# Retention branch of the mixer moved to feature-major layout: pre-centred values, group-norm variance by matmul, reciprocal square root on ScalarE, gates projected transposed

A Trainium2 kernel in Tile, reviewed for correctness before it was run.

## The reference

~~~python
import math
import jax, jax.numpy as jnp
from jax import lax
import numpy as np
D_MODEL = 1024
BATCH = 1
SEQ = 512
DEPTH = 2
HEAD_DIM = 64
ATTN_Q_HEADS = D_MODEL // (2 * HEAD_DIM)
ATTN_KV_HEADS = max(1, ATTN_Q_HEADS // 4)
RET_HEADS = D_MODEL // (2 * HEAD_DIM)
ATTN_WIDTH = ATTN_Q_HEADS * HEAD_DIM
KV_WIDTH = ATTN_KV_HEADS * HEAD_DIM
RET_WIDTH = RET_HEADS * HEAD_DIM
MIX_WIDTH = ATTN_WIDTH + RET_WIDTH
IN_SPLITS = (ATTN_WIDTH,
             ATTN_WIDTH + KV_WIDTH,
             ATTN_WIDTH + 2 * KV_WIDTH,
             ATTN_WIDTH + 2 * KV_WIDTH + RET_WIDTH,
             ATTN_WIDTH + 2 * KV_WIDTH + 2 * RET_WIDTH,
             ATTN_WIDTH + 2 * KV_WIDTH + 3 * RET_WIDTH)
IN_WIDTH = ATTN_WIDTH + 2 * KV_WIDTH + 4 * RET_WIDTH
WINDOW = 128
ATTN_BLOCK = 128
RET_CHUNK = 128
ROPE_THETA = 10000.0
RET_THETA = 10000.0
D_FF = ((8 * D_MODEL // 3 + 127) // 128) * 128
LN_EPS = 1e-5
GN_EPS = 1e-6
DEEPNORM_ALPHA = (2 * DEPTH) ** 0.25
DEEPNORM_BETA = (8 * DEPTH) ** -0.25
kernel_name = "hybrid_swa_sink_retention_macaron_deepnorm"
def layer_norm(x, g, b):
    xf = x.astype(jnp.float32)
    mu = jnp.mean(xf, axis=-1, keepdims=True)
    var = jnp.mean(jnp.square(xf - mu), axis=-1, keepdims=True)
    return ((xf - mu) * lax.rsqrt(var + LN_EPS)).astype(x.dtype) * g + b
def swiglu_ffn(x, w_gu, w_down):
    a, u = jnp.split(x @ w_gu, 2, axis=-1)
    return (jax.nn.silu(a) * u) @ w_down
def rope_tables(seq):
    pos = jnp.arange(seq, dtype=jnp.float32)
    inv_freq = ROPE_THETA ** (-jnp.arange(0, HEAD_DIM, 2, dtype=jnp.float32) / HEAD_DIM)
    ang = pos[:, None] * inv_freq[None, :]
    return jnp.cos(ang), jnp.sin(ang)
def retention_rotation_tables(seq):
    pos = jnp.arange(seq, dtype=jnp.float32)
    ang_freq = 1.0 / (RET_THETA ** jnp.linspace(0.0, 1.0, HEAD_DIM // 2, dtype=jnp.float32))
    ang = pos[:, None] * ang_freq[None, :]
    return jnp.cos(ang), jnp.sin(ang)
def apply_rope(x, cos, sin):
    c = cos[:, None, :].astype(x.dtype)
    s = sin[:, None, :].astype(x.dtype)
    x1, x2 = jnp.split(x, 2, axis=-1)
    return jnp.concatenate([x1 * c - x2 * s, x2 * c + x1 * s], axis=-1)
def apply_pair_rotation(x, cos, sin):
    c = cos[:, None, :].astype(x.dtype)
    s = sin[:, None, :].astype(x.dtype)
    xe = x[..., 0::2]
    xo = x[..., 1::2]
    return jnp.stack([xe * c - xo * s, xo * c + xe * s], axis=-1).reshape(x.shape)
def sliding_window_sink_attention(q, k, v, sinks):
    B, S, Hq, D = q.shape
    Hkv = k.shape[2]
    G = Hq // Hkv
    C = ATTN_BLOCK
    N = S // C
    qb = (q * (HEAD_DIM ** -0.5)).reshape(B, N, C, Hkv, G, D)
    def with_prev_block(t):
        tb = t.reshape(B, N, C, Hkv, D)
        prev = jnp.pad(tb, ((0, 0), (1, 0), (0, 0), (0, 0), (0, 0)))[:, :-1]
        return jnp.concatenate([prev, tb], axis=2)
    kk = with_prev_block(k)
    vv = with_prev_block(v)
    s = jnp.einsum('bnqhgd,bnkhd->bnhgqk', qb, kk).astype(jnp.float32)
    q_idx = jnp.arange(C)[:, None]
    k_rel = jnp.arange(2 * C)[None, :] - C
    rel = q_idx - k_rel
    band = (rel >= 0) & (rel < WINDOW)
    valid = (jnp.arange(N)[:, None] * C + k_rel) >= 0
    mask = band[None, :, :] & valid[:, None, :]
    s = jnp.where(mask[None, :, None, None, :, :], s, -jnp.inf)
    sink = sinks.astype(jnp.float32).reshape(Hkv, G)[None, None, :, :, None, None]
    m = jnp.maximum(jnp.max(s, axis=-1, keepdims=True), sink)
    p = jnp.exp(s - m)
    denom = jnp.sum(p, axis=-1, keepdims=True) + jnp.exp(sink - m)
    o = jnp.einsum('bnhgqk,bnkhd->bnqhgd', (p / denom).astype(v.dtype), vv)
    return o.reshape(B, S, Hq * D)
def multiscale_retention(q, k, v, gate):
    B, S, H, D = q.shape
    C = RET_CHUNK
    N = S // C
    log_gamma = jnp.log1p(-jnp.exp2(-5.0 - jnp.arange(H, dtype=jnp.float32)))
    idx = jnp.arange(C, dtype=jnp.float32)
    diff = idx[:, None] - idx[None, :]
    decay = jnp.where(diff[None] >= 0,
                      jnp.exp(jnp.maximum(diff, 0.0)[None] * log_gamma[:, None, None]), 0.0)
    w_k = jnp.exp((C - 1.0 - idx)[None, :] * log_gamma[:, None])
    w_q = jnp.exp((idx + 1.0)[None, :] * log_gamma[:, None])
    g_chunk = jnp.exp(C * log_gamma)
    qc = q.reshape(B, N, C, H, D)
    kc = k.reshape(B, N, C, H, D)
    vc = v.reshape(B, N, C, H, D)
    scores = jnp.einsum('bnihd,bnjhd->bnhij', qc, kc) * decay
    intra = jnp.einsum('bnhij,bnjhe->bnihe', scores, vc)
    kv = jnp.einsum('bnjhd,hj,bnjhe->bnhde', kc, w_k, vc)
    def step(state, kv_n):
        return state * g_chunk[None, :, None, None] + kv_n, state
    init = jnp.zeros((B, H, D, D), dtype=kv.dtype)
    _, states = lax.scan(step, init, jnp.moveaxis(kv, 1, 0))
    states = jnp.moveaxis(states, 0, 1)
    cross = jnp.einsum('bnihd,hi,bnhde->bnihe', qc, w_q, states)
    o = (intra + cross).reshape(B, S, H, D).astype(jnp.float32)
    mu = jnp.mean(o, axis=-1, keepdims=True)
    var = jnp.mean(jnp.square(o - mu), axis=-1, keepdims=True)
    o = ((o - mu) * lax.rsqrt(var + GN_EPS)).reshape(B, S, H * D).astype(gate.dtype)
    return jax.nn.silu(gate) * o
def hybrid_mixer(x, w_in, w_out, sinks, rope_cos, rope_sin, ret_cos, ret_sin):
    B, S, _ = x.shape
    h = x @ w_in
    qa, ka, va, qr, kr, vr, gr = jnp.split(h, IN_SPLITS, axis=-1)
    qa = apply_rope(qa.reshape(B, S, ATTN_Q_HEADS, HEAD_DIM), rope_cos, rope_sin)
    ka = apply_rope(ka.reshape(B, S, ATTN_KV_HEADS, HEAD_DIM), rope_cos, rope_sin)
    va = va.reshape(B, S, ATTN_KV_HEADS, HEAD_DIM)
    y_attn = sliding_window_sink_attention(qa, ka, va, sinks)
    qr = apply_pair_rotation(qr.reshape(B, S, RET_HEADS, HEAD_DIM), ret_cos, ret_sin)
    kr = apply_pair_rotation(kr.reshape(B, S, RET_HEADS, HEAD_DIM), ret_cos, ret_sin) * (HEAD_DIM ** -0.5)
    y_ret = multiscale_retention(qr, kr, vr.reshape(B, S, RET_HEADS, HEAD_DIM), gr)
    return jnp.concatenate([y_attn, y_ret], axis=-1) @ w_out
def setup_inputs(seed: int = 0) -> dict:
    key = jax.random.key(seed)
    ks = jax.random.split(key, 16)
    f32 = jnp.float32
    x = jax.random.normal(ks[0], (BATCH, SEQ, D_MODEL), f32)
    col_scale = jnp.concatenate([
        jnp.ones((ATTN_WIDTH + KV_WIDTH,), f32),
        jnp.full((KV_WIDTH,), DEEPNORM_BETA, f32),
        jnp.ones((2 * RET_WIDTH,), f32),
        jnp.full((RET_WIDTH,), DEEPNORM_BETA, f32),
        jnp.ones((RET_WIDTH,), f32)])
    w_in = jax.random.normal(ks[1], (DEPTH, D_MODEL, IN_WIDTH), f32) * (D_MODEL ** -0.5) * col_scale
    w_out = jax.random.normal(ks[2], (DEPTH, MIX_WIDTH, D_MODEL), f32) * (MIX_WIDTH ** -0.5) * DEEPNORM_BETA
    attn_sinks = 0.5 * jax.random.normal(ks[3], (DEPTH, ATTN_Q_HEADS), f32)
    ffn1_w_gu = jax.random.normal(ks[4], (DEPTH, D_MODEL, 2 * D_FF), f32) * (D_MODEL ** -0.5) * DEEPNORM_BETA
    ffn1_w_down = jax.random.normal(ks[5], (DEPTH, D_FF, D_MODEL), f32) * (D_FF ** -0.5) * DEEPNORM_BETA
    ffn2_w_gu = jax.random.normal(ks[6], (DEPTH, D_MODEL, 2 * D_FF), f32) * (D_MODEL ** -0.5) * DEEPNORM_BETA
    ffn2_w_down = jax.random.normal(ks[7], (DEPTH, D_FF, D_MODEL), f32) * (D_FF ** -0.5) * DEEPNORM_BETA
    ln1_g = 1.0 + 0.02 * jax.random.normal(ks[8], (DEPTH, D_MODEL), f32)
    ln1_b = 0.02 * jax.random.normal(ks[9], (DEPTH, D_MODEL), f32)
    ln2_g = 1.0 + 0.02 * jax.random.normal(ks[10], (DEPTH, D_MODEL), f32)
    ln2_b = 0.02 * jax.random.normal(ks[11], (DEPTH, D_MODEL), f32)
    ln3_g = 1.0 + 0.02 * jax.random.normal(ks[12], (DEPTH, D_MODEL), f32)
    ln3_b = 0.02 * jax.random.normal(ks[13], (DEPTH, D_MODEL), f32)
    return {"x": x, "w_in": w_in, "w_out": w_out, "attn_sinks": attn_sinks,
            "ffn1_w_gu": ffn1_w_gu, "ffn1_w_down": ffn1_w_down,
            "ffn2_w_gu": ffn2_w_gu, "ffn2_w_down": ffn2_w_down,
            "ln1_g": ln1_g, "ln1_b": ln1_b, "ln2_g": ln2_g, "ln2_b": ln2_b,
            "ln3_g": ln3_g, "ln3_b": ln3_b}
def reference(x, w_in, w_out, attn_sinks, ffn1_w_gu, ffn1_w_down, ffn2_w_gu, ffn2_w_down,
              ln1_g, ln1_b, ln2_g, ln2_b, ln3_g, ln3_b):
    S = x.shape[1]
    rope_cos, rope_sin = rope_tables(S)
    ret_cos, ret_sin = retention_rotation_tables(S)
    for l in range(DEPTH):
        x = layer_norm(DEEPNORM_ALPHA * x + 0.5 * swiglu_ffn(x, ffn1_w_gu[l], ffn1_w_down[l]),
                       ln1_g[l], ln1_b[l])
        x = layer_norm(DEEPNORM_ALPHA * x + hybrid_mixer(x, w_in[l], w_out[l], attn_sinks[l],
                                                         rope_cos, rope_sin, ret_cos, ret_sin),
                       ln2_g[l], ln2_b[l])
        x = layer_norm(DEEPNORM_ALPHA * x + 0.5 * swiglu_ffn(x, ffn2_w_gu[l], ffn2_w_down[l]),
                       ln3_g[l], ln3_b[l])
    return x
_drawn_inputs = setup_inputs
def setup_inputs(seed=0):
    import zlib
    import numpy as np
    out = dict(_drawn_inputs(seed))
    spreads = {}
    factors = {}
    for name, (base, spread) in spreads.items():
        noise = np.random.default_rng([zlib.crc32(name.encode()), seed]).standard_normal(out[name].shape)
        drawn = base * np.exp(spread * noise) if base else spread * noise
        out[name] = __import__('jax').numpy.asarray(drawn.astype(out[name].dtype))
    for name, factor in factors.items():
        out[name] = (out[name] * factor).astype(out[name].dtype)
    return out
~~~

## The kernel before

This version passed the check below.

Parts that the change does not touch are left out, as marked.

~~~python
import math
from contextlib import ExitStack
import concourse.bass as bass
from concourse import mybir
from concourse.masks import make_identity
F32 = mybir.dt.float32
F32R = mybir.dt.float32r
AF = mybir.ActivationFunctionType
ALU = mybir.AluOpType
AX = mybir.AxisListType
PSUM = bass.MemoryType.PSUM
DEPTH = 2
SEQ = 512
D = 1024
DFF = 2816
P = 128
KC = D // P
NFP = DFF // 256
NF = DFF // P
NT = SEQ // P
HD = 64
ALPHA = (2 * DEPTH) ** 0.25
LN_EPS = 1e-5
GN_EPS = 1e-6
SCALE = HD ** -0.5
TAIL = 2
FIRSTKEY = (0, 0)
GROUPS = 5
HALF = 2 * GROUPS
FIRST = 2 * HALF
PAIRS = [(m, min(4, HALF - m)) for m in range(0, HALF, 4)]
UBUFS = 6
AHEAD = 8
LOOK = 6
DELAY = (5, 5, 9, 9)
STEPS = ((4, 2, 2), (3, 2, 3), (3, 3, 2), (3, 2, 2))
QA, KA, VA, QR, KR, VR, GR = 0, 512, 640, 768, 1280, 1792, 2304
SYNC = mybir.DependencyInfo(mybir.DependencyClass.Sync, mybir.DependencyReason.DATA)
NOSYNC = mybir.DependencyInfo(mybir.DependencyClass.NoSync, mybir.DependencyReason.DATA)
class Weights:
    def __init__(self, T, items):
        self.T, self.items = T, items
        self.emitted = self.taken = self.out = 0
# ... lines 44 to 73 left out
    def take(self):
        self.out += 1
        return self.T.units()
    def get(self):
        self.pump()
        self.taken += 1
        return self.ready.pop(0)
    def done(self, n=1):
        self.out -= n
        self.pump()
class Trunk:
    def __init__(self, tc, ctx):
# ... lines 86 to 98 left out
        self.base = ctx.enter_context(tc.tile_pool(name="base", bufs=1))
        self.rawp = ctx.enter_context(tc.tile_pool(name="rawp", bufs=2))
        self.near = ctx.enter_context(tc.tile_pool(name="near", bufs=1))
        nc.gpsimd.memset(self.near.tile([P, 16], F32, name="apart"), 0.0)
        self.unit = ctx.enter_context(tc.tile_pool(name="unit", bufs=UBUFS))
        self.small = ctx.enter_context(tc.tile_pool(name="small", bufs=3))
        self.psum = ctx.enter_context(tc.tile_pool(name="psum", bufs=8, space=PSUM))
        nc.gpsimd.memset(self.small.tile([P, 8], F32, tag="behind", name="behind", bufs=1), 0.0)
        self.ident = self.base.tile([P, P], F32, name="ident")
        make_identity(nc, self.ident)
        self.mhalf = self.base.tile([P, 8], F32, name="mhalf")
        nc.vector.memset(self.mhalf, -0.5)
        self.stats = [self.base.tile([P, 2, 8], F32, name=f"st{i}") for i in range(3)]
        self.norms = 0
        self.xh = self.base.tile([P, KC, SEQ], F32R, name="xh")
        self.xl = self.base.tile([P, KC, SEQ], F32R, name="xl")
        self.Y = self.base.tile([P, NT, D], F32, name="Y")
    def spawn(self, gen, delay=0):
        task = [self.now + delay, gen]
        self.tasks.append(task)
# ... lines 119 to 126 left out
    def step(self):
        self.now += 1
        for task in list(self.tasks):
            while task in self.tasks and task[0] <= self.now:
                self.run(task)
    def finish(self, tasks):
        for task in tasks:
            while task in self.tasks:
# ... lines 135 to 138 left out
    def ps(self):
        return self.psum.tile([P, 512], F32, tag="ps", name=self.nm("ps"))
    def raw(self):
        return self.rawp.tile([P, 2048], F32, tag="raw", name=self.nm("raw"))
    def units(self, pool=None, tag="u", bufs=None):
        pool = pool or self.unit
        kw = {} if bufs is None else {"bufs": bufs}
        hi = pool.tile([P, 1024], F32R, tag=tag + "h", name=self.nm("uh"), **kw)
        lo = pool.tile([P, 1024], F32R, tag=tag + "l", name=self.nm("ul"), **kw)
        return hi, lo
    def split(self, hi, lo, src):
        a = self.nc.scalar.copy(hi, src)
        b = self.low = self.nc.vector.tensor_sub(lo, src, hi.bitcast(F32))
# ... lines 152 to 154 left out
    def fetch(self, dst, src):
        ins = self.nc.sync.dma_start(dst, src)
        if self.pace is not None:
            self.tc.add_manual_dep(ins.ins, self.pace.ins.name, SYNC, reason="the queues are for the sums first")
    def mm3(self, out, a, b, start, stop, **kw):
        (ah, al), (bh, bl) = a, b
        mm, keep = self.nc.tensor.matmul, self.tc.keep_in_program_order
# ... lines 162 to 164 left out
    def chain(self, ins, prev):
        if prev is not None:
            self.tc.add_manual_dep(ins.ins, prev.ins.name, NOSYNC, reason="bank order")
        return ins
    def cols_item(self, w, c0, key):
        def load():
            v = self.raw().rearrange("p (k c) -> p k c", k=KC)
# ... lines 172 to 193 left out
        return [(key, load, None, cut(c)) for c in range(2)]
    def pair_item(self, w, c0, key):
        load = self.cols_item(w, c0, key)[0][1]
        def cut(c):
# ... lines 198 to 204 left out
        return [(key, load, None, cut(c)) for c in range(2)]
    def heads_item(self, w, cp, key):
        def load():
            v = self.raw().rearrange("p (k v e) -> p k v e", k=KC, v=2)
# ... lines 209 to 218 left out
        return [(key, load, None, cut(c)) for c in range(2)]
    def wide_item(self, w, c0, kh, key):
        def load():
            v = self.raw().rearrange("p (k c) -> p k c", k=4)
# ... lines 223 to 230 left out
        return [(key, load, None, cut(j)) for j in range(2)]
    def rows_item(self, w, r0, key, pools, heads=False):
        def load():
            v = self.raw().rearrange("p (c n) -> p c n", c=2)
# ... lines 235 to 248 left out
    def seven_items(self, a, u):
# ... lines 250 to 259 left out
        def s12(q):
            def go(v, hi, lo):
                s = sums[q] = self.spool.tile([P, 4, KC // 2, P], F32, tag="S", name=self.nm("S"), bufs=2)
# ... lines 263 to 284 left out
        return [(ka, la, None, first), (ku, lu, None, first), (ka, la, None, s12(0)), (ku, lu, None, last),
                (ku, lu, None, s12(1)), (None, None, None, s34(0)), (None, None, None, s34(1))]
    def ffn_items(self, gu, down, key):
        items = []
        for fp in range(NFP):
# ... lines 290 to 299 left out
    def down_items(self, w, key, tail):
        R = {}
# ... lines 302 to 305 left out
        def begin(i, m, place, go):
            def f(*args):
# ... lines 308 to 310 left out
                R[i, m] = pool.tile([P, n, 512], F32, tag=tag, name=self.nm("R"), bufs=2)
# ... lines 312 to 329 left out
        def plain(m):
            k0, n = PAIRS[m]
            def load():
                v = self.raw()[:, : n * 512].rearrange("p (k c) -> p k c", k=n)
                self.nc.sync.dma_start(v, rows(1, 0, k0, n))
                return v
            def go(q):
                def f(v, hi, lo):
                    hv, lv = (t.rearrange("p (k c) -> p k c", k=2) for t in (hi, lo))
                    self.split(hv, lv, v[:, 2 * q : 2 * q + 2, :])
                    return hv, lv
                return f
            return [((key, "b", m), load, None, go(q)) for q in range(n // 2)]
        def hook(items, at, *args):
            items[at] = items[at][:3] + (begin(*args, items[at][3]),)
        p2 = [item for m in range(len(PAIRS)) for item in plain(m)]
        p1, p5, p6, p4 = product(0, (0, 1)), product(0, (1, 1)), product(0, (1, 0)), product(0)
# ... lines 347 to 353 left out
    def mix_items(self, w_in, w_out, key):
        items = self.cols_item(w_in, KA, (key, "kv"))
        for cp in range(2):
            items += self.heads_item(w_in, cp, (key, "q", cp))
        for kh in range(2):
            items += self.wide_item(w_in, VR, kh, (key, "vr", kh))
        for pp in range(2):
            k = self.pair_item(w_in, KR + pp * 256, (key, "kr", pp))
            q = self.pair_item(w_in, QR + pp * 256, (key, "qr", pp))
            items += k + q
        for kh in range(2):
            items += self.wide_item(w_in, GR, kh, (key, "gr", kh))
        for j in range(4):
            items += self.rows_item(w_out, j * 256, (key, "o", j), [self.out_units if j < 2 else None] * 2, j < 2)
        return items
    def proj(self, out, u, t0, t1):
        hv, lv = u
        for k in range(KC):
            self.mm3(out, (hv[:, k, :], lv[:, k, :]),
                     (self.xh[:, k, t0:t1], self.xl[:, k, t0:t1]), k == 0, k == KC - 1)
            if k == KC - 1 or (k == KC // 2 - 1 and t1 - t0 == SEQ):
                yield
    def lead(self, out, u, n):
        for _ in range(n):
            self.tc.keep_in_program_order(
                self.nc.tensor.matmul(out[:, :256], u[0][:, 0, :], u[0].rearrange("p k c -> p (k c)")[:, :256],
                                      start=True, stop=True, skip_group_check=True))
    def projs(self, *args):
        for _ in self.proj(*args):
            self.step()
    def proj_tok(self, out, us, t):
        ts = slice(t * P, (t + 1) * P)
        for k in range(KC):
            hv, lv = us[k // 2]
            self.mm3(out, (self.xh[:, k, ts], self.xl[:, k, ts]), (hv[:, k % 2, :], lv[:, k % 2, :]),
                     k == 0, k == KC - 1)
            if k % 4 == 3:
                self.step()
    def warm(self, n):
        b = self.ps()
        for _ in range(n):
            self.nc.tensor.matmul(b[:, :P], self.ident, self.ident, start=True, stop=True)
    def to_xT(self, src, t, c0, dst=None):
        nc = self.nc
        xh, xl = dst or (self.xh, self.xl)
        b = self.ps()
        for c in range(4):
            ins = nc.tensor.transpose(b[:, c * P : (c + 1) * P], src[:, c * P : (c + 1) * P], self.ident)
            if self.hard:
                self.tc.keep_in_program_order(ins)
# ... lines 404 to 418 left out
    def load_ln(self, pool, g, b, tag="ln", bufs=None):
        kw = {} if bufs is None else {"bufs": bufs}
        gb = pool.tile([P, 2, D], F32, tag=tag, name=self.nm("ln"), **kw)
# ... lines 422 to 424 left out
    def norm(self, t, halves, gb, out=None, delay=4, scale=(ALPHA, ALPHA)):
# ... lines 426 to 435 left out
        mv = self.small.tile([P, 3], F32, tag="mv", name=self.nm("mv"))
# ... lines 437 to 439 left out
        rs = self.small.tile([P, 1], F32, tag="rs", name=self.nm("rs"))
# ... lines 441 to 452 left out
    def ffn(self, g_, b, out=None):
        nc, tc, W = self.nc, self.tc, self.W
        with ExitStack() as ctx:
            hpool = ctx.enter_context(tc.tile_pool(name=self.nm("ffnh"), bufs=1))
            self.spool = ctx.enter_context(tc.tile_pool(name=self.nm("ffns"), bufs=1))
            gctx = ExitStack()
            gp = self.gpool = gctx.enter_context(tc.tile_pool(name=self.nm("ffng"), bufs=1))
            hT = hpool.tile([P, NF, SEQ], F32, name=self.nm("hT"))
            H = KC // 2
            Th = gp.tile([P, 4, H, 256], F32R, name=self.nm("Th"))
            Tl = gp.tile([P, 4, H, 256], F32R, name=self.nm("Tl"))
            x = hT[:, NF - KC :, :]
            B = [[x[:, i * H : (i + 1) * H, j * 256 : (j + 1) * 256] for j in range(2)] for i in range(2)]
            spare = hT[:, NF - KC - H : NF - KC, :256]
            def whole(i):
# ... lines 468 to 470 left out
                tc.add_manual_dep(ins.ins, self.powers[2 + i].ins.name, NOSYNC, reason="the norm first")
            def add(i, j):
                ks, ts = slice(i * H, (i + 1) * H), slice(j * 256, (j + 1) * 256)
                tc.keep_in_program_order(nc.vector.tensor_add(B[i][j], self.xh[:, ks, ts].bitcast(F32),
                                                              self.xl[:, ks, ts].bitcast(F32)))
            def sums_of_x():
# ... lines 477 to 489 left out
                yield 1
            def product(out, u, ui, b, new=True):
                for k in range(H):
                    self.mm3(out[:, :256], (u[0][:, ui * H + k, :], u[1][:, ui * H + k, :]),
# ... lines 494 to 499 left out
            def glu7(fp):
                A, B, C, Q = [], [], [], []
                for m in range(2):
                    A.append(self.ps())
                    B.append(self.ps())
                    Q.append(gp.tile([P, 3, 256], F32, tag="Q", name=self.nm("Q"), bufs=4))
# ... lines 506 to 526 left out
                for m in range(2):
                    u = W.get()
                    product(A[m], u, 0, T3, False)
                    R = gp.tile([P, 256], F32, tag="third", name=self.nm("third"), bufs=2)
# ... lines 531 to 538 left out
                s21 = gp.tile([P, 256], F32, tag="s21", name=self.nm("s21"), bufs=2)
# ... lines 540 to 548 left out
            def gate(f, a, u, t0, t1):
                sa = gp.tile([P, 768], F32, tag="Q", name=self.nm("Q"), bufs=4)
# ... lines 551 to 631 left out
            pool = self.fpool = ctx.enter_context(tc.tile_pool(name=self.nm("ffnd"), bufs=1))
            acc = [[self.ps() for _ in range(2)] for _ in range(NT)]
            calls = [0]
            def part(m, i, j):
                k0, n = PAIRS[m]
                f = j * HALF + k0
                return hT[:, f : f + n, i * 256 : (i + 1) * 256]
            def operand(src):
                calls[0] += 1
                k, h = ((4, 0), (0, 0), (0, 1), (4, 1))[calls[0] % 4 if out is not None or calls[0] < 20 else 2]
# ... lines 642 to 645 left out
            s1 = pool.tile([P, 4, 256], F32, tag="tlh", name=self.nm("s1"), bufs=TAIL)
            def after(ins, *ij):
                tc.add_manual_dep(ins.ins, self.lows[0, (ij,)].ins.name, NOSYNC, reason="splits first")
# ... lines 649 to 659 left out
            def operands():
# ... lines 661 to 673 left out
                room = pool.tile([P, 2, TAIL, 512], F32R, tag="hr", name=self.nm("hr"), bufs=2)
# ... lines 675 to 698 left out
            left, right = [acc[t][0] for t in (0, 1)], [acc[t][1] for t in (0, 1)]
            def into(banks, t0, q, scale, sign=ALU.add):
                for i, b_ in enumerate(banks):
                    y = self.Y[:, t0 + i, q * 512 : (q + 1) * 512]
# ... lines 703 to 709 left out
            for n, (banks, new, more) in enumerate((
# ... lines 711 to 722 left out
                for g in range(GROUPS):
                    u, h = take()
                    seventh(banks, u, h, new and g == 0)
                    if more and g == GROUPS - 1:
                        into(banks, *more)
                    W.done(2 if n == 0 and g == 1 else 1)
            us = [take() for _ in range(GROUPS)] if out is not None else []
            for t in range(2, NT):
                for u, h in us:
                    seventh(low, u, h, False, (t - 2,))
                tail(t)
            W.done(len(us))
    def big(self, shape, dt=F32):
        return self.mpool.tile(shape, dt, tag="t4k", name=self.nm("b"), bufs=8)
    def out_units(self):
        return self.big([P, 1024], F32R), self.big([P, 1024], F32R)
    def tmp(self, tag, bufs, dt=F32):
        return self.cpool.tile([P, 512], dt, tag=tag, name=self.nm(tag), bufs=bufs)
    def mixer(self, sinks, cst, g, b):
        nc, tc, W = self.nc, self.tc, self.W
        with ExitStack() as ctx:
            cp = self.cpool = ctx.enter_context(tc.tile_pool(name=self.nm("mixc"), bufs=1))
            pool = self.mpool = ctx.enter_context(tc.tile_pool(name=self.nm("mix"), bufs=1))
            self.c = {}
            c = self.c
            def const(name, tag=None):
                ap = cst[name]
                c[name] = cp.tile(list(ap.shape), F32, tag=tag or name, name=self.nm(name))
                nc.sync.dma_start(c[name], ap)
            const("ropeC", "cos")
            const("ropeS", "sin")
            for name in ("over", "under", "causal", "diag", "rsc"):
                const(name)
            sk = c["sk"] = cp.tile([P, 8], F32, name=self.nm("sk"))
            nc.sync.dma_start(sk, sinks.partition_broadcast(P))
            c["nsk"] = cp.tile([P, 8], F32, name=self.nm("nsk"))
            nc.vector.tensor_scalar_mul(c["nsk"], sk, -1.0)
            self.kT = [self.tmp("qk", 6, F32R) for _ in range(2)]
            vaT = self.tmp("rr", 10)
            va = self.va = cp.tile([P, NT, P], F32, name=self.nm("va"))
            self.qT = [[self.big([P, 2, SEQ], F32R) for _ in range(2)] for _ in range(2)]
            self.O = pool.tile([P, NT, 512], F32, name=self.nm("O"))
            yah = pool.tile([P, 4, SEQ], F32R, name=self.nm("yah"))
            yal = pool.tile([P, 4, SEQ], F32R, name=self.nm("yal"))
            self.ya = (yah, yal)
            vr = self.vr = pool.tile([P, NT, 512], F32, tag="vr", name=self.nm("vr"))
            def emit_T(kind, u, t0, t1):
                n = t1 - t0
                b_ = self.ps()
                self.projs(b_[:, :n], u, t0, t1)
                C, S = c["ropeC"][:, t0:t1], c["ropeS"][:, t0:t1]
                if kind == "v":
                    nc.scalar.copy(vaT[:, t0:t1], b_[:, :n])
                    return
                r_ = self.tmp("rr", 10)
                self.rotate(r_[:, :n], b_, C, S, n)
                if kind == "k":
                    hi, lo = (x[:, t0:t1] for x in self.kT)
                else:
                    hi, lo = (x[:, kind % 2, t0:t1] for x in self.qT[kind // 2])
                self.split(hi, lo, r_[:, :n])
            first = [(kind, W.get()) for kind in ("k", "v", 0, 1, 2)]
            self.finish(self.pend[:2])
            for kind, u in first:
                if kind in (1, 2):
                    self.finish([self.pend[1 + kind]])
                emit_T(kind, u, 0, 256)
            self.pend = []
            for kind, u in first:
                emit_T(kind, u, 256, SEQ)
                W.done()
            emit_T(3, W.get(), 0, SEQ)
            W.done()
            const("retC", "cos")
            const("retS", "sin")
            b_ = self.ps()
            for n in range(NT):
                nc.tensor.transpose(b_[:, n * P : (n + 1) * P], vaT[:, n * P : (n + 1) * P], self.ident)
            nc.scalar.copy(va, b_.rearrange("p (n c) -> p n c", n=NT))
            att, ret = [], []
            us = [W.get() for _ in range(4)]
            for t in range(NT):
                acc = self.ps()
                self.proj_tok(acc, us, t)
                if t == 0:
                    for n in range(NT):
                        att.append(self.spawn(self.attention(n), 5 * n))
                nc.scalar.copy(vr[:, t, :], acc)
            W.done(4)
            for pp in range(2):
                kq = [[None, None], [None, None]]
                for i in range(2):
                    for cc in range(2):
                        b_ = self.ps()
                        self.projs(b_, W.get(), 0, SEQ)
                        W.done()
                        dst = self.tmp("qk", 6)
                        self.rotate(dst, b_, c["retC"], c["retS"], SEQ)
                        kq[cc][i] = dst
                        if i:
                            p = pp * 2 + cc
                            ret.append(self.spawn(self.retention(p, kq[cc][1], kq[cc][0]), STEPS[p][0]))
            us = [W.get() for _ in range(4)]
            gates = []
            for t in range(NT):
                acc = self.ps()
                self.proj_tok(acc, us, t)
                sg = self.tmp("rr", 10)
                nc.scalar.activation(sg, acc, AF.Silu)
                gates.append(sg)
                if t == 2:
                    self.finish(att)
            W.done(4)
            def gated(t):
                nc.vector.tensor_mul(gates[t], gates[t], self.O[:, t, :])
                yield 1
                self.to_xT(gates[t], t, 0)
            wo = [W.get() for _ in range(8)]
            self.pend = []
            accs = {}
            def half(t, part):
                ts = slice(t * P, (t + 1) * P)
                if part == 0:
                    accs[t] = [self.ps() for _ in range(2)]
                yh, yl = (self.xh, self.xl) if part else self.ya
                for cc in range(4):
                    j = part * 4 + cc
                    for h in range(2):
                        hs = slice(h * 512, (h + 1) * 512)
                        self.mm3(accs[t][h], (yh[:, cc, ts], yl[:, cc, ts]), (wo[j][0][:, hs], wo[j][1][:, hs]),
                                 j == 0, j == 7)
                    if cc % 2:
                        self.step()
                if part:
                    self.norm(t, accs[t], gb)
            half(0, 0)
            self.finish(ret)
            gb = self.load_ln(pool, g, b, "vr")
            gd = [self.spawn(gated(t), 2 * t) for t in range(NT)]
            half(1, 0)
            for t in range(NT):
                self.finish([gd[t]])
                half(t, 1)
                if t + 2 < NT:
                    half(t + 2, 0)
            W.done(4)
    def rotate(self, dst, src, C, S, n):
        nc = self.nc
        sw = self.tmp("sw", 2)
        for q in range(4):
            o = q ^ 1
            nc.scalar.copy(sw[q * 32 : q * 32 + 32, :n], src[o * 32 : o * 32 + 32, :n])
        nc.vector.tensor_mul(dst, src[:, :n], C)
        nc.gpsimd.tensor_mul(sw[:, :n], sw[:, :n], S)
        nc.vector.tensor_add(dst, dst, sw[:, :n])
    def attention(self, n):
        nc = self.nc
# ... lines 880 to 882 left out
        nb = nk // P
        ns = slice(n * P, (n + 1) * P)
        mm = nc.tensor.matmul
        s = self.big([P, 8, P])
        over = c["over"].bitcast(mybir.dt.int32)[:, None, :].to_broadcast([P, 2, P])
        for c2 in range(2):
            sb = [self.ps().rearrange("p (c k) -> p c k", c=2) for _ in range(2)]
            q, k = self.qT[c2], self.kT
            for cc in range(2):
                for i, (qi, ki) in enumerate(((0, 0), (0, 1), (1, 0))):
                    for kv in range(2):
                        pr = slice(kv * HD, (kv + 1) * HD)
                        mm(sb[kv][:, cc, :nk], q[qi][pr, cc, ns], k[ki][pr, k0 : k0 + nk], start=i == 0, stop=i == 2)
            for kv in range(2):
                h0 = kv * 4 + c2 * 2
                nc.scalar.copy(s[:, h0 : h0 + 2, :], sb[kv][:, :, nk - P : nk])
                ahead = sb[kv][:, :, :P] if n else c["rsc"][:, 3:4, 4:5].to_broadcast([P, 2, P])
                nc.vector.copy_predicated(s[:, h0 : h0 + 2, :], over, ahead)
        for kv in range(2):
            hs = slice(kv * 4, kv * 4 + 4)
            den = self.small.tile([P, 4], F32, tag="den", name=self.nm("den"))
            m = self.small.tile([P, 4], F32, tag="m", name=self.nm("m"))
            nc.vector.tensor_reduce(out=m, in_=s[:, hs, :], op=ALU.max, axis=AX.X)
            nc.vector.scalar_tensor_tensor(out=m, in0=m, scalar=-SCALE, in1=c["nsk"][:, hs], op0=ALU.mult, op1=ALU.min)
            es = self.small.tile([P, 4], F32, tag="es", name=self.nm("es"))
            nc.vector.tensor_add(es, m, c["sk"][:, hs])
            for cc in range(4):
                h = kv * 4 + cc
                nc.scalar.activation(s[:, h, :], s[:, h, :], AF.Exp, bias=m[:, cc : cc + 1], scale=SCALE,
                                     accum_out=den[:, cc : cc + 1])
            nc.scalar.activation(es, es, AF.Exp)
            nc.vector.tensor_add(den, den, es)
            nc.vector.reciprocal(den, den)
            for cc in range(4):
                h = kv * 4 + cc
                nc.scalar.activation(s[:, h, :], s[:, h, :], AF.Copy, scale=den[:, cc : cc + 1])
            yield 3 + kv
        pT = []
        for kv in range(2):
            pT.append(self.big([P, 2, 512]))
            tb = self.ps()
            for cc in range(4):
                nc.tensor.transpose(tb[:, cc * P : (cc + 1) * P], s[:, kv * 4 + cc, :], self.ident)
            if n:
                for kb, mask in enumerate(("under", "causal")):
                    nc.vector.tensor_tensor(out=pT[kv][:, kb, :].rearrange("p (c q) -> p c q", c=4),
                                            in0=tb.rearrange("p (c q) -> p c q", c=4),
                                            in1=c[mask][:, None, :].to_broadcast([P, 4, P]), op=ALU.mult)
            else:
                nc.scalar.copy(pT[kv][:, 0, :], tb)
        yield 2
        yb = self.ps()
        for kb in range(nb):
            blk = n - nb + 1 + kb
            for kv in range(2):
                cs = slice(kv * HD, (kv + 1) * HD)
                mm(yb[cs, :], self.va[:, blk, cs], pT[kv][:, kb, :], start=kb == 0, stop=kb == nb - 1)
        self.split(self.ya[0][:, :, ns], self.ya[1][:, :, ns], yb.rearrange("p (c q) -> p c q", c=4))
    def retention(self, p, qT, kT):
        nc = self.nc
        c, vr, O = self.c, self.vr, self.O
        cj, wk, wq, g128 = (c["rsc"][:, i, :] for i in range(4))
        hp = slice(2 * p, 2 * p + 2)
        ST = []
        banks = [self.ps() for _ in range(2)]
        for n in range(NT):
            ns = slice(n * P, (n + 1) * P)
            for h, sb in enumerate(banks):
                pr = slice(h * HD, (h + 1) * HD)
                nc.tensor.matmul(sb[:, ns], kT[pr, ns], qT[pr, ns], start=True, stop=True)
        for h, sb in enumerate(banks):
            st = self.tmp("rr", 10).rearrange("p (n i) -> p n i", n=NT)
            nc.vector.scalar_tensor_tensor(out=st, in0=sb.rearrange("p (n i) -> p n i", n=NT),
                                           scalar=cj[:, 2 * p + h : 2 * p + h + 1],
                                           in1=c["causal"][:, None, :].to_broadcast([P, NT, P]),
                                           op0=ALU.mult, op1=ALU.mult)
            ST.append(st)
        kb = self.ps()
        for n in range(NT - 1):
            ns = slice(n * P, (n + 1) * P)
            nc.tensor.transpose(kb[:, ns], kT[:, ns], self.ident)
        N3 = (NT - 1) * P
        kw = self.tmp("rr", 10)[:, :N3]
        nc.vector.tensor_tensor(out=kw.rearrange("p (n h e) -> p n h e", n=NT - 1, h=2),
                                in0=kb[:, :N3].rearrange("p (n h e) -> p n h e", n=NT - 1, h=2),
                                in1=wk[:, None, hp, None].to_broadcast([P, NT - 1, 2, HD]), op=ALU.mult)
        yield STEPS[p][1]
        kvb = self.ps()
        for n in range(NT - 1):
            ns = slice(n * P, (n + 1) * P)
            nc.tensor.matmul(kvb[:, ns], kw[:, ns], vr[:, n, p * P : (p + 1) * P], start=True, stop=True)
        st = self.tmp("rr", 10)[:, :N3].rearrange("p (n e) -> p n e", n=NT - 1)
        nc.vector.tensor_tensor(out=st, in0=kvb[:, :N3].rearrange("p (n e) -> p n e", n=NT - 1),
                                in1=c["diag"][:, None, :].to_broadcast([P, NT - 1, P]), op=ALU.mult)
        for n in range(1, NT - 1):
            nc.vector.scalar_tensor_tensor(out=st[:, n, :], in0=st[:, n - 1, :], scalar=g128[:, p : p + 1],
                                           in1=st[:, n, :], op0=ALU.mult, op1=ALU.add)
        yield STEPS[p][2]
        ob = self.ps()
        prev = None
        for n in range(NT):
            ns = slice(n * P, (n + 1) * P)
            if n:
                ins = nc.tensor.matmul(ob[:, ns], qT[:, ns], st[:, n - 1, :], start=True, stop=False)
                prev = self.chain(ins, prev)
            for h in range(2):
                o0 = n * P + h * HD
                ins = nc.tensor.matmul(ob[:, o0 : o0 + HD], ST[h][:, n, :],
                                       vr[:, n, p * P + h * HD : p * P + (h + 1) * HD],
                                       start=n == 0, stop=n == 0 or h == 1)
                prev = self.chain(ins, prev)
        G = 2 * NT
        oc = self.tmp("rr", 10).rearrange("p (n h e) -> p n h e", n=NT, h=2)
        nc.vector.tensor_tensor(out=oc, in0=ob.rearrange("p (n h e) -> p n h e", n=NT, h=2),
                                in1=wq[:, None, hp, None].to_broadcast([P, NT, 2, HD]), op=ALU.mult)
        ocg = oc.rearrange("p n h e -> p (n h) e")
        mu = self.small.tile([P, G], F32, tag="gmu", name=self.nm("gmu"))
        nc.vector.tensor_reduce(out=mu, in_=ocg, op=ALU.add, axis=AX.X)
        nc.vector.tensor_scalar_mul(mu, mu, 1.0 / HD)
        nc.vector.tensor_tensor(out=ocg, in0=ocg, in1=mu[:, :, None].to_broadcast([P, G, HD]), op=ALU.subtract)
        sq = self.tmp("rr", 10).rearrange("p (g e) -> p g e", g=G)
        nc.scalar.activation(sq, ocg, AF.Square)
        yield 2
        var = self.small.tile([P, G], F32, tag="gvar", name=self.nm("gvar"))
        nc.vector.tensor_reduce(out=var, in_=sq, op=ALU.add, axis=AX.X)
        nc.vector.tensor_scalar(out=var, in0=var, scalar1=1.0 / HD, scalar2=GN_EPS, op0=ALU.mult, op1=ALU.add)
        nc.gpsimd.tensor_tensor(out=var, in0=var, in1=self.mhalf[:, :G], op=ALU.pow)
        nc.vector.tensor_tensor(out=O[:, :, p * P : (p + 1) * P].rearrange("p n (h e) -> p n h e", h=2), in0=oc,
                                in1=var.rearrange("p (n h) -> p n h", n=NT)[:, :, :, None].to_broadcast([P, NT, 2, HD]),
                                op=ALU.mult)
def build(tc, x, w_in, w_out, sinks, f1gu, f1d, f2gu, f2d, l1g, l1b, l2g, l2b, l3g, l3b, cst, out):
    with ExitStack() as ctx:
        T = Trunk(tc, ctx)
        nc = tc.nc
        def load_x(t, cs=slice(0, D)):
            nc.sync.dma_start(T.Y[:, t, cs], x[0, t * P : (t + 1) * P, cs])
        for t in range(2):
            load_x(t, slice(0, 512))
        T.warm(7)
        items = []
        for l in range(DEPTH):
            items += T.ffn_items(f1gu[l], f1d[l], (l, 0))
            items += T.mix_items(w_in[l], w_out[l], (l, 1))
            items += T.ffn_items(f2gu[l], f2d[l], (l, 2))
        T.W = Weights(T, items)
        for i in (0, 1):
            T.W.load(items[i][0], items[i][1])
        for t in range(2):
            load_x(t, slice(512, D))
        for fn in T.later[0] + T.later[1]:
            fn()
        load_x(2)
        load_x(3)
        for t in range(2):
            T.to_xT(T.Y[:, t, :512], t, 0)
        T.warm(2)
        T.W.pump(2)
        T.later = None
        T.pend = [T.spawn(T.y_to_xT(t), DELAY[3]) for t in range(2, NT)]
        for l in range(DEPTH):
            T.ffn(l1g[l], l1b[l])
            T.mixer(sinks[l], cst, l2g[l], l2b[l])
            T.ffn(l3g[l], l3b[l], out[0] if l == DEPTH - 1 else None)
def tables():
    import numpy as np
    f = np.float32
    pos = np.arange(SEQ, dtype=f)
    rope_f = f(10000.0) ** (-np.arange(0, HD, 2, dtype=f) / f(HD))
    ret_f = f(1.0) / (f(10000.0) ** np.linspace(0.0, 1.0, HD // 2, dtype=f))
    t = {}
    for nm, fr in (("rope", rope_f), ("ret", ret_f)):
        ang = (pos[:, None] * fr[None, :]).astype(f)
        c, s = np.cos(ang).T, np.sin(ang).T
        t[nm + "C"] = np.concatenate([c, c, c, c], 0)
        t[nm + "S"] = np.concatenate([-s, s, -s, s], 0)
    i, j = np.arange(P)[:, None], np.arange(P)[None, :]
    big = np.finfo(f).max
    t["over"] = (j > i).astype(f)
    t["under"] = (i > j).astype(f)
    t["causal"] = (j >= i).astype(f)
    t["diag"] = ((i // HD) == (j // HD)).astype(f)
    lg = np.log1p(-np.exp2(-5.0 - np.arange(8, dtype=np.float64)))
    a = np.arange(P, dtype=np.float64)[:, None]
    r = np.zeros((P, 4, 8))
    r[:, 0] = np.exp(-(a + 1.0) * lg) * SCALE
    r[:, 1] = np.exp((P - 1.0 - a) * lg) * SCALE
    r[:, 2] = np.exp((a + 1.0) * lg)
    g = np.exp(P * lg)
    for p in range(4):
        r[:HD, 3, p], r[HD:, 3, p] = g[2 * p], g[2 * p + 1]
    r[:, 3, 4] = -big
    t["rsc"] = r
    return {n: np.ascontiguousarray(v, dtype=f) for n, v in t.items()}
_INS = ['x', 'w_in', 'w_out', 'attn_sinks', 'ffn1_w_gu', 'ffn1_w_down', 'ffn2_w_gu', 'ffn2_w_down',
        'ln1_g', 'ln1_b', 'ln2_g', 'ln2_b', 'ln3_g', 'ln3_b']
_OUTS = [((1, SEQ, D), 'float32')]
def kernel(**inputs):
    import numpy as _np
    import concourse.bacc as _bacc
    import concourse.tile as _tile
    from concourse import mybir as _mybir
    from concourse.bass_utils import run_bass_kernel_spmd as _run
    nc = _bacc.Bacc("TRN2", target_bir_lowering=False, num_devices=1, dynamic_dma_scratch_size=2048)
    arrays, args, cst = {}, [], {}
    for name in _INS:
        a = _np.ascontiguousarray(inputs[name])
        arrays[f"in_{name}_dram"] = a
        args.append(nc.dram_tensor(f"in_{name}_dram", a.shape, _mybir.dt.from_np(a.dtype), kind="ExternalInput").ap())
    for name, a in tables().items():
        arrays[f"c_{name}_dram"] = a
        cst[name] = nc.dram_tensor(f"c_{name}_dram", a.shape, _mybir.dt.from_np(a.dtype), kind="ExternalInput").ap()
    out = nc.dram_tensor("out_0_dram", _OUTS[0][0], F32, kind="ExternalOutput").ap()
    with _tile.TileContext(nc) as tc:
        build(tc, *args, cst, out)
    r = _run(nc, [arrays], core_ids=[0])
    return r.results[0]["out_0_dram"]
~~~

## The change

The retention output is now built with features on partitions and tokens along the free axis, so the gated result goes straight into `xh`/`xl` and the PE transposes of the gated result disappear. Values are centred per head as they leave PSUM, which makes the group-norm mean zero by linearity. The variance is a block-diagonal ones matmul over a hi/lo split of the squares. The inverse root is `Abs_reciprocal_sqrt` plus one Newton step, whose factor of -0.5 is folded into the gate multiply, and the gate weights are loaded as column units to match.

~~~diff
--- before.py
+++ after.py
@@ -360,10 +360,10 @@
         for pp in range(2):
             k = self.pair_item(w_in, KR + pp * 256, (key, "kr", pp))
             q = self.pair_item(w_in, QR + pp * 256, (key, "qr", pp))
             items += k + q
-        for kh in range(2):
-            items += self.wide_item(w_in, GR, kh, (key, "gr", kh))
+        for pp in range(2):
+            items += self.cols_item(w_in, GR + pp * 256, (key, "gr", pp))
         for j in range(4):
             items += self.rows_item(w_out, j * 256, (key, "o", j), [self.out_units if j < 2 else None] * 2, j < 2)
         return items
     def proj(self, out, u, t0, t1):
@@ -750,16 +750,21 @@
                 c[name] = cp.tile(list(ap.shape), F32, tag=tag or name, name=self.nm(name))
                 nc.sync.dma_start(c[name], ap)
             const("ropeC", "cos")
             const("ropeS", "sin")
-            for name in ("over", "under", "causal", "diag", "rsc"):
+            for name in ("over", "under", "causal", "rsc", "wqT"):
                 const(name)
+            ones = self.ones = cp.tile([P, P], F32R, name=self.nm("ones"))
+            c["diag"] = ones.bitcast(F32)
+            staged = self.tmp("rr", 9)[:, :P]
+            nc.sync.dma_start(staged, cst["diag"])
+            nc.scalar.copy(ones, staged)
             sk = c["sk"] = cp.tile([P, 8], F32, name=self.nm("sk"))
             nc.sync.dma_start(sk, sinks.partition_broadcast(P))
             c["nsk"] = cp.tile([P, 8], F32, name=self.nm("nsk"))
             nc.vector.tensor_scalar_mul(c["nsk"], sk, -1.0)
             self.kT = [self.tmp("qk", 6, F32R) for _ in range(2)]
-            vaT = self.tmp("rr", 10)
+            vaT = self.tmp("rr", 9)
             va = self.va = cp.tile([P, NT, P], F32, name=self.nm("va"))
             self.qT = [[self.big([P, 2, SEQ], F32R) for _ in range(2)] for _ in range(2)]
             self.O = pool.tile([P, NT, 512], F32, name=self.nm("O"))
             yah = pool.tile([P, 4, SEQ], F32R, name=self.nm("yah"))
@@ -773,9 +778,9 @@
                 C, S = c["ropeC"][:, t0:t1], c["ropeS"][:, t0:t1]
                 if kind == "v":
                     nc.scalar.copy(vaT[:, t0:t1], b_[:, :n])
                     return
-                r_ = self.tmp("rr", 10)
+                r_ = self.tmp("rr", 9)
                 self.rotate(r_[:, :n], b_, C, S, n)
                 if kind == "k":
                     hi, lo = (x[:, t0:t1] for x in self.kT)
                 else:
@@ -806,9 +811,9 @@
                 self.proj_tok(acc, us, t)
                 if t == 0:
                     for n in range(NT):
                         att.append(self.spawn(self.attention(n), 5 * n))
-                nc.scalar.copy(vr[:, t, :], acc)
+                self.centre(vr[:, t, :], acc)
             W.done(4)
             for pp in range(2):
                 kq = [[None, None], [None, None]]
                 for i in range(2):
@@ -821,23 +826,23 @@
                         kq[cc][i] = dst
                         if i:
                             p = pp * 2 + cc
                             ret.append(self.spawn(self.retention(p, kq[cc][1], kq[cc][0]), STEPS[p][0]))
-            us = [W.get() for _ in range(4)]
             gates = []
-            for t in range(NT):
+            for p in range(4):
                 acc = self.ps()
-                self.proj_tok(acc, us, t)
-                sg = self.tmp("rr", 10)
+                self.projs(acc, W.get(), 0, SEQ)
+                W.done()
+                sg = self.tmp("rr", 9)
                 nc.scalar.activation(sg, acc, AF.Silu)
                 gates.append(sg)
-                if t == 2:
+                if p == 2:
                     self.finish(att)
-            W.done(4)
-            def gated(t):
-                nc.vector.tensor_mul(gates[t], gates[t], self.O[:, t, :])
-                yield 1
-                self.to_xT(gates[t], t, 0)
+            self.finish(ret)
+            for p in range(4):
+                o = self.O[:, p, :]
+                nc.vector.scalar_tensor_tensor(out=o, in0=gates[p], scalar=-0.5, in1=o, op0=ALU.mult, op1=ALU.mult)
+                self.split(self.xh[:, p, :], self.xl[:, p, :], o)
             wo = [W.get() for _ in range(8)]
             self.pend = []
             accs = {}
             def half(t, part):
@@ -855,14 +860,11 @@
                         self.step()
                 if part:
                     self.norm(t, accs[t], gb)
             half(0, 0)
-            self.finish(ret)
             gb = self.load_ln(pool, g, b, "vr")
-            gd = [self.spawn(gated(t), 2 * t) for t in range(NT)]
             half(1, 0)
             for t in range(NT):
-                self.finish([gd[t]])
                 half(t, 1)
                 if t + 2 < NT:
                     half(t + 2, 0)
             W.done(4)
@@ -940,9 +942,9 @@
         self.split(self.ya[0][:, :, ns], self.ya[1][:, :, ns], yb.rearrange("p (c q) -> p c q", c=4))
     def retention(self, p, qT, kT):
         nc = self.nc
         c, vr, O = self.c, self.vr, self.O
-        cj, wk, wq, g128 = (c["rsc"][:, i, :] for i in range(4))
+        cj, wk, g128 = (c["rsc"][:, i, :] for i in (0, 1, 3))
         hp = slice(2 * p, 2 * p + 2)
         ST = []
         banks = [self.ps() for _ in range(2)]
         for n in range(NT):
@@ -950,9 +952,9 @@
             for h, sb in enumerate(banks):
                 pr = slice(h * HD, (h + 1) * HD)
                 nc.tensor.matmul(sb[:, ns], kT[pr, ns], qT[pr, ns], start=True, stop=True)
         for h, sb in enumerate(banks):
-            st = self.tmp("rr", 10).rearrange("p (n i) -> p n i", n=NT)
+            st = self.tmp("rr", 9).rearrange("p (n i) -> p n i", n=NT)
             nc.vector.scalar_tensor_tensor(out=st, in0=sb.rearrange("p (n i) -> p n i", n=NT),
                                            scalar=cj[:, 2 * p + h : 2 * p + h + 1],
                                            in1=c["causal"][:, None, :].to_broadcast([P, NT, P]),
                                            op0=ALU.mult, op1=ALU.mult)
@@ -961,56 +963,62 @@
         for n in range(NT - 1):
             ns = slice(n * P, (n + 1) * P)
             nc.tensor.transpose(kb[:, ns], kT[:, ns], self.ident)
         N3 = (NT - 1) * P
-        kw = self.tmp("rr", 10)[:, :N3]
+        kw = self.tmp("rr", 9)[:, :N3]
         nc.vector.tensor_tensor(out=kw.rearrange("p (n h e) -> p n h e", n=NT - 1, h=2),
                                 in0=kb[:, :N3].rearrange("p (n h e) -> p n h e", n=NT - 1, h=2),
                                 in1=wk[:, None, hp, None].to_broadcast([P, NT - 1, 2, HD]), op=ALU.mult)
         yield STEPS[p][1]
         kvb = self.ps()
         for n in range(NT - 1):
             ns = slice(n * P, (n + 1) * P)
             nc.tensor.matmul(kvb[:, ns], kw[:, ns], vr[:, n, p * P : (p + 1) * P], start=True, stop=True)
-        st = self.tmp("rr", 10)[:, :N3].rearrange("p (n e) -> p n e", n=NT - 1)
+        st = self.tmp("rr", 9)[:, :N3].rearrange("p (n e) -> p n e", n=NT - 1)
         nc.vector.tensor_tensor(out=st, in0=kvb[:, :N3].rearrange("p (n e) -> p n e", n=NT - 1),
                                 in1=c["diag"][:, None, :].to_broadcast([P, NT - 1, P]), op=ALU.mult)
         for n in range(1, NT - 1):
             nc.vector.scalar_tensor_tensor(out=st[:, n, :], in0=st[:, n - 1, :], scalar=g128[:, p : p + 1],
                                            in1=st[:, n, :], op0=ALU.mult, op1=ALU.add)
         yield STEPS[p][2]
         ob = self.ps()
         prev = None
+        for n in range(1, NT):
+            ns = slice(n * P, (n + 1) * P)
+            prev = self.chain(nc.tensor.matmul(ob[:, ns], st[:, n - 1, :], qT[:, ns], start=True, stop=False,
+                                               skip_group_check=True), prev)
         for n in range(NT):
             ns = slice(n * P, (n + 1) * P)
-            if n:
-                ins = nc.tensor.matmul(ob[:, ns], qT[:, ns], st[:, n - 1, :], start=True, stop=False)
-                prev = self.chain(ins, prev)
             for h in range(2):
-                o0 = n * P + h * HD
-                ins = nc.tensor.matmul(ob[:, o0 : o0 + HD], ST[h][:, n, :],
-                                       vr[:, n, p * P + h * HD : p * P + (h + 1) * HD],
-                                       start=n == 0, stop=n == 0 or h == 1)
-                prev = self.chain(ins, prev)
-        G = 2 * NT
-        oc = self.tmp("rr", 10).rearrange("p (n h e) -> p n h e", n=NT, h=2)
-        nc.vector.tensor_tensor(out=oc, in0=ob.rearrange("p (n h e) -> p n h e", n=NT, h=2),
-                                in1=wq[:, None, hp, None].to_broadcast([P, NT, 2, HD]), op=ALU.mult)
-        ocg = oc.rearrange("p n h e -> p (n h) e")
-        mu = self.small.tile([P, G], F32, tag="gmu", name=self.nm("gmu"))
-        nc.vector.tensor_reduce(out=mu, in_=ocg, op=ALU.add, axis=AX.X)
+                hs = slice(h * HD, (h + 1) * HD)
+                prev = self.chain(nc.tensor.matmul(ob[hs, ns], vr[:, n, p * P + h * HD : p * P + (h + 1) * HD],
+                                                   ST[h][:, n, :], start=n == 0, stop=True,
+                                                   skip_group_check=True), prev)
+        o = O[:, p, :]
+        nc.vector.tensor_tensor(out=o.rearrange("p (n i) -> p n i", n=NT), in0=ob.rearrange("p (n i) -> p n i", n=NT),
+                                in1=c["wqT"][:, p, None, :].to_broadcast([P, NT, P]), op=ALU.mult)
+        sq = self.tmp("rr", 9)
+        nc.scalar.activation(sq, o, AF.Square)
+        hi, lo = (self.tmp("rr", 9, F32R) for _ in range(2))
+        nc.scalar.copy(hi, sq)
+        nc.vector.tensor_sub(lo, sq, hi.bitcast(F32))
+        yield 2
+        vb = self.ps()
+        for i, v in enumerate((hi, lo)):
+            self.tc.keep_in_program_order(nc.tensor.matmul(vb, self.ones, v, start=i == 0, stop=i == 1))
+        y0, t = (self.tmp("rr", 9) for _ in range(2))
+        nc.scalar.activation(y0, vb, AF.Abs_reciprocal_sqrt, bias=c["rsc"][:, 2, 0:1], scale=1.0 / HD)
+        nc.scalar.activation(t, y0, AF.Square, scale=HD ** -0.5)
+        nc.vector.scalar_tensor_tensor(out=t, in0=vb, scalar=HD * GN_EPS, in1=t, op0=ALU.add, op1=ALU.mult)
+        nc.vector.tensor_mul(o, o, y0)
+        nc.vector.scalar_tensor_tensor(out=o, in0=t, scalar=-3.0, in1=o, op0=ALU.add, op1=ALU.mult)
+    def centre(self, dst, src):
+        nc = self.nc
+        sv, dv = (v.rearrange("p (h e) -> p h e", e=HD) for v in (src, dst))
+        mu = self.small.tile([P, 8], F32, tag="gmu", name=self.nm("gmu"))
+        nc.vector.tensor_reduce(out=mu, in_=sv, op=ALU.add, axis=AX.X)
         nc.vector.tensor_scalar_mul(mu, mu, 1.0 / HD)
-        nc.vector.tensor_tensor(out=ocg, in0=ocg, in1=mu[:, :, None].to_broadcast([P, G, HD]), op=ALU.subtract)
-        sq = self.tmp("rr", 10).rearrange("p (g e) -> p g e", g=G)
-        nc.scalar.activation(sq, ocg, AF.Square)
-        yield 2
-        var = self.small.tile([P, G], F32, tag="gvar", name=self.nm("gvar"))
-        nc.vector.tensor_reduce(out=var, in_=sq, op=ALU.add, axis=AX.X)
-        nc.vector.tensor_scalar(out=var, in0=var, scalar1=1.0 / HD, scalar2=GN_EPS, op0=ALU.mult, op1=ALU.add)
-        nc.gpsimd.tensor_tensor(out=var, in0=var, in1=self.mhalf[:, :G], op=ALU.pow)
-        nc.vector.tensor_tensor(out=O[:, :, p * P : (p + 1) * P].rearrange("p n (h e) -> p n h e", h=2), in0=oc,
-                                in1=var.rearrange("p (n h) -> p n h", n=NT)[:, :, :, None].to_broadcast([P, NT, 2, HD]),
-                                op=ALU.mult)
+        nc.vector.tensor_tensor(out=dv, in0=sv, in1=mu[:, :, None].to_broadcast([P, 8, HD]), op=ALU.subtract)
 def build(tc, x, w_in, w_out, sinks, f1gu, f1d, f2gu, f2d, l1g, l1b, l2g, l2b, l3g, l3b, cst, out):
     with ExitStack() as ctx:
         T = Trunk(tc, ctx)
         nc = tc.nc
@@ -1065,14 +1073,16 @@
     a = np.arange(P, dtype=np.float64)[:, None]
     r = np.zeros((P, 4, 8))
     r[:, 0] = np.exp(-(a + 1.0) * lg) * SCALE
     r[:, 1] = np.exp((P - 1.0 - a) * lg) * SCALE
-    r[:, 2] = np.exp((a + 1.0) * lg)
+    r[:, 2] = GN_EPS
     g = np.exp(P * lg)
     for p in range(4):
         r[:HD, 3, p], r[HD:, 3, p] = g[2 * p], g[2 * p + 1]
     r[:, 3, 4] = -big
     t["rsc"] = r
+    own = lg.reshape(4, 2).T.repeat(HD, 0)
+    t["wqT"] = np.exp((np.arange(P) + 1.0) * own[:, :, None])
     return {n: np.ascontiguousarray(v, dtype=f) for n, v in t.items()}
 _INS = ['x', 'w_in', 'w_out', 'attn_sinks', 'ffn1_w_gu', 'ffn1_w_down', 'ffn2_w_gu', 'ffn2_w_down',
         'ln1_g', 'ln1_b', 'ln2_g', 'ln2_b', 'ln3_g', 'ln3_b']
 _OUTS = [((1, SEQ, D), 'float32')]
~~~

## The check

The check is the build for the chip, then a run in the instruction-level simulator with its race detector on. The run must end, and the outputs must be finite and agree with the reference within bounds. The ways it can end:

A. it passes
B. a data race: two accesses to the same memory (SBUF, PSUM or DRAM) that nothing orders, a PSUM bank conflict among them
C. a semaphore race: a wait that different increments can meet, or an increment or clear that is not ordered with a wait and can change what the wait sees
D. deadlock or hang: instructions wait on each other for ever, whether the build finds the cycle, the simulator stops, or the run times out
E. NaN or inf turns up in an output or on the way
F. wrong values: finite, but they differ from the reference by more than the check allows
G. a read of memory that was never written or still holds another tile's data, or an access out of bounds
H. the build refuses the kernel: no space, an operand or instruction that the hardware rules do not allow, or a check of the builder such as low-precision accumulation
I. the chip stops the program with an error

## The review, before the run

**Least trusted: the accumulation in `ob` (stage C of `retention`).** `ob` is one bank, [128, 512] fp32, holding four 128-column chunks.

The old loop finished one chunk before the next began: cross with `start=True`, then its two intra matmuls, with `chain` ("bank order") fixing that order. The new code first issues three cross matmuls:
- `nc.tensor.matmul(ob[:, ns], st[:, n - 1, :], qT[:, ns], start=True, stop=False, skip_group_check=True)` for n = 1, 2, 3.

It then issues the intra matmuls with `start=n == 0`. The Trainium skill's PSUM page says a starting matmul clears the written bits of the whole 2 KiB bank in every quadrant it writes, not just its own columns. Tracing the bits:
- Cross n=1 sets columns 128–255.
- Cross n=2 clears the bank, then sets 256–383.
- Cross n=3 clears the bank, then sets 384–511.
- Intra n=0, h=0 has `start=True` on partitions 0–63. It clears quadrants 0 and 1 and sets columns 0–127. h=1 does the same for quadrants 2 and 3.
- Intra n=1..3 have `start=False`, but every bit in their columns is clear, so they overwrite instead of add.

The cross-chunk state is therefore lost for chunks 1 to 3, which is 384 of 512 tokens in all eight heads. Even without the n=0 start, only chunk 3 would keep its cross term. `chain` pins this order, so scheduling cannot rescue it. `skip_group_check=True` silences the check that objects to open groups sharing a bank. Every location is written and finite, and the group norm rescales whatever remains, so the symptom is wrong numbers. A safe form gives `start=True` only to the first matmul in the bank, or keeps the per-chunk order.

The remaining doubt is whether the simulator clears bank-wide or only the addressed columns. It follows the written bits, and the old ordering fits bank-wide tracking.

**Slots of `rr` (10 → 9).** Following `STEPS` and two steps per projection, the overlap peaks around retention 2 and 3 beside the gates. At `sg1` the live set is ST2×2, st2, sg0, sg1, ST3×2, kw3 = 8. At stage C of p=2 it is sg0, sg1, ST3×2, st3, sq, hi, lo = 8. At stage C of p=3 it is sg0–2, hi2, lo2, sq3, hi3, lo3 = 8. This fits nine, and every visible `rr` call uses 9.

**SBUF space.** `wqT` adds 2 KiB per partition and `rr` gives back 2 KiB. `ones` replaces `diag` at equal size, and `gvar` goes away.

**Weight units.** Two `wide_item` calls and two `cols_item` calls both give four units. There are four gets and four single `W.done()` calls against one `W.done(4)`. The `out_units` tiles share `t4k` with attention, but the get/done sequence up to the gates is unchanged.

**PSUM banks.** `vb` is allocated and consumed within stage D, and `ob` dies in stage C. Nothing new crosses a yield.

**Layouts.** Cross gives out[e,i] = Σ st[d,e]·q[d,i], correct with the block-diagonal `st`. Intra uses V as the stationary operand onto `ob[hs, ns]`, the same 64-partition output pattern as attention's `yb`. `own = lg.reshape(4, 2).T.repeat(HD, 0)` gives head 2p+(e≥64). `xh[:, p, :]` matches `wo[4 + cc]`.

**WAR on `xh`.** All gate projections precede the splits that overwrite it, and Tile orders the accesses.

**Dtypes.** `ones`, `hi` and `lo` are written as F32R by engines, and 0/1 is exact. `staged` is copied before `ones` is read.

**Numerics of the norm.** t = (vb + 64ε)·y0²/64, then (t−3)·o·y0, then −0.5 in the gate: a correct Newton step. The `rsc` row 2 bias is `GN_EPS` and nothing else reads that row. Centring V is exact by linearity. `Abs_reciprocal_sqrt` carries a small risk of being refused.

Chances: A 0.26, B 0.01, C 0.01, D 0.03, E 0.01, F 0.62, G 0.01, H 0.04, I 0.01.

Forecast: F.

## The result

The version gave wrong values.

~~~text
output 0 (1, 512, 1024): relative error 1.548e-01 (under 2e-2 is asked for); farthest at (0, 129, 494): -0.38491126894950867 for 0.6633742451667786
~~~

## Why

The fault is in the third stage of `retention`, where `ob` is filled. `ob` comes from `self.ps()`, so it is one [128, 512] fp32 bank. It holds the four 128-token chunks side by side in its columns.

The changed code starts three chunks before finishing any of them:

- `prev = self.chain(nc.tensor.matmul(ob[:, ns], st[:, n - 1, :], qT[:, ns], start=True, stop=False,` runs for n = 1, 2, 3.
- Then the intra matmuls run for n = 0 to 3 with `start=n == 0, stop=True`.

A starting matmul clears the written bits of the whole bank in each quadrant it writes. It does not clear data. The bits then go as follows:

1. Cross n=1 sets columns 128–255.
2. Cross n=2 clears the bank's bits and sets 256–383.
3. Cross n=3 clears them again and sets 384–511.
4. Intra n=0 starts once per head. h=0 clears the bits on partitions 0–63 and h=1 on 64–127. Only columns 0–127 are set afterwards.
5. Intra n = 1, 2, 3 do not start. They find clear bits in their columns, so they overwrite the cross term.

Chunks 1 to 3 therefore lose all contribution from earlier chunks. Chunk 0 has none to lose. `chain` fixes exactly this order. By its name `skip_group_check=True` turns off a check; it leaves the `start` flags that drive the bits as they are, and the old calls on `ob` did not carry it.

The old loop used the same `start` flags safely. It issued a chunk's cross matmul and then both of its intra matmuls, so nothing cleared the chunk's bits before its sum was complete.

The message fits. The farthest element is at token 129, which is position 1 of chunk 1. The causal intra term there covers only tokens 128 and 129, and the lost cross term covers the 128 tokens before them. Early positions of a later chunk should suffer most. Every location is still written and finite, so no NaN appears.

No repair is shown. A small one is to put the cross matmul back inside the per-chunk loop, under `if n:`, ahead of that chunk's two intra matmuls, with the flags as they are. Each start then comes before its own chunk's additions and after every earlier chunk is finished. The equivalent is to keep the new order with `start=n == 1` on the cross matmuls and `start=False` on every intra matmul. The first cross write spans all 128 partitions, clears all four quadrants once, and every later first write finds clear bits. Neither was run; by the rule above either one would restore the sum. Removing only `skip_group_check=True` leaves the starts where they are, so it would not restore the sum.

By reading, the rest of the change has nothing to do with the lost term: `centre`, `wqT`, the Newton step, the gate projections, the weight units and the nine `rr` slots. No run isolates them. The evidence does not settle whether the whole 1.548e-01 comes from `ob`, nor whether the repaired version would come under 2e-2. In particular, the simulator's accuracy for `Abs_reciprocal_sqrt` is not shown.

## On a chip

Yes, it would do harm: the Trainium skill's PSUM page reports, measured on trn2, that one group's starting matmul clears another open group's bits in the same bank and quadrant, so the next accumulating matmul overwrites the partial sum without any error. By that rule the chip would also lose the cross-chunk term in chunks 1 to 3. This kernel itself was not run on a chip.

## The review in hindsight

The review named the fault and the right letter. The deciding step was tracing the written bits matmul by matmul across `ob`, ending in "Intra n=1..3 have `start=False`, but every bit in their columns is clear, so they overwrite instead of add." It also tied the order to `chain`, so the scheduler could not rescue the sum.

It left open whether clearing is bank-wide or only over the addressed columns, and kept 0.26 for a pass. The skill page it cited gives the bank-wide rule, and the simulator follows the written bits, so that doubt could have been smaller.

It could also have said where the error would peak. The causal mask leaves the first tokens of chunks 1 to 3 few intra terms beside the cross term, and the reported token 129 is such a place.

## What to carry to other kernels

When matmuls into one PSUM bank are reordered, list them in issue order and track the written bits per column and quadrant through every start. Disjoint columns do not protect an open group, because a start clears bits across the whole bank in the quadrants it writes. Check that each group is finished before the next one in its bank and quadrants starts, or that the start falls only on the first matmul into each quadrant of the bank, that every quadrant written gets one, and that the groups use disjoint columns. Treat a newly added `skip_group_check=True` as a reason to do this trace by hand.
